# A change to a kernel

A Trainium2 kernel in raw Bass. Each change is traced through the code before it is run; then its result is given, and at the end why.

## The inputs

From the reference program:

~~~python
D_MODEL = 1024
BATCH = 1
SEQ = 1024
DEPTH = 1
CHUNK = 64
GMLP_BLOCK = 128
GMLP_WIDTH = D_MODEL
GMLP_GROUPS = 8
GMLP_GROUP_DIM = GMLP_WIDTH // GMLP_GROUPS
CONV_WIDTH = D_MODEL
CONV_K = 3
PEER_HEADS = 8
PEER_KEY_DIM = 256
PEER_HALF = PEER_KEY_DIM // 2
PEER_N_KEYS = 128
PEER_N_EXPERTS = PEER_N_KEYS * PEER_N_KEYS
PEER_TOPK = 16
PEER_TOKEN_BLOCK = 128
IN_COLS = 2 * GMLP_WIDTH + 3 * CONV_WIDTH + 2 * D_MODEL
DEEPNORM_ALPHA = (2.0 * DEPTH) ** 0.25
DEEPNORM_BETA = (8.0 * DEPTH) ** -0.25
LN_EPS = 1e-5
kernel_name = "hybrid_gmlp_shortconv_peer_deepnorm_adaln"
_drawn_inputs = setup_inputs
def setup_inputs(seed: int = 0) -> dict:
    key = jax.random.key(seed)
    ks = jax.random.split(key, 24)
    nrm = lambda k, shape, s: jax.random.normal(k, shape, jnp.float32) * s
    L, D = DEPTH, D_MODEL
    gate_bias = jnp.concatenate([jnp.zeros((2 * D,)), jnp.ones((D,))] * 2)
    return {
        "x": nrm(ks[0], (BATCH, SEQ, D), 1.0),
        "c": nrm(ks[1], (BATCH, D), 1.0),
        "w_cond": nrm(ks[2], (L, D, 6 * D), 0.5 * D ** -0.5),
        "b_cond": gate_bias[None] + nrm(ks[3], (L, 6 * D), 0.02),
        "w_in": nrm(ks[4], (L, D, IN_COLS), D ** -0.5),
        "gmlp_ln_g": 1.0 + nrm(ks[5], (L, GMLP_WIDTH), 0.05),
        "gmlp_ln_b": nrm(ks[6], (L, GMLP_WIDTH), 0.02),
        "w_spatial": nrm(ks[7], (L, GMLP_GROUPS, GMLP_BLOCK, GMLP_BLOCK), GMLP_BLOCK ** -0.5),
        "b_spatial": 1.0 + nrm(ks[8], (L, GMLP_GROUPS, GMLP_BLOCK), 0.1),
        "conv_w": nrm(ks[9], (L, CONV_K, CONV_WIDTH), CONV_K ** -0.5),
        "p_a": nrm(ks[10], (L, GMLP_WIDTH, D), DEEPNORM_BETA * GMLP_WIDTH ** -0.5),
        "p_b": nrm(ks[11], (L, CONV_WIDTH, D), DEEPNORM_BETA * CONV_WIDTH ** -0.5),
        "w_o": nrm(ks[12], (L, D, D), DEEPNORM_BETA * D ** -0.5),
        "ln1_g": 1.0 + nrm(ks[13], (L, D), 0.05),
        "ln1_b": nrm(ks[14], (L, D), 0.02),
        "w_q_peer": nrm(ks[15], (L, D, PEER_HEADS * PEER_KEY_DIM), D ** -0.5),
        "sub_keys": nrm(ks[16], (L, PEER_HEADS, 2, PEER_N_KEYS, PEER_HALF), PEER_HALF ** -0.5),
        "expert_u": nrm(ks[17], (L, PEER_N_EXPERTS, D), D ** -0.5),
        "expert_v": nrm(ks[18], (L, PEER_N_EXPERTS, D), DEEPNORM_BETA),
        "ln2_g": 1.0 + nrm(ks[19], (L, D), 0.05),
        "ln2_b": nrm(ks[20], (L, D), 0.02),
    }
def setup_inputs(seed=0):
    import zlib
    import numpy as np
    out = dict(_drawn_inputs(seed))
    spreads = {}
    factors = {'gmlp_ln_b': 4.299, 'ln2_b': 2.951}
    for name, (base, spread) in spreads.items():
        noise = np.random.default_rng([zlib.crc32(name.encode()), seed]).standard_normal(out[name].shape)
        drawn = base * np.exp(spread * noise) if base else spread * noise
        out[name] = __import__('jax').numpy.asarray(drawn.astype(out[name].dtype))
    for name, factor in factors.items():
        out[name] = (out[name] * factor).astype(out[name].dtype)
    return out
~~~

## The kernel

This version passes the check below. Parts that the changes do not touch are left out, as marked.

~~~python
from contextlib import ExitStack
import numpy as np
import concourse.bass as bass
from concourse import mybir
ALU = mybir.AluOpType
ACT = mybir.ActivationFunctionType
F32 = mybir.dt.float32
F16 = mybir.dt.float16
U32 = mybir.dt.uint32
I32 = mybir.dt.int32
AX_X = mybir.AxisListType.X
P = 128
D = 1024
S = 1024
KD = D // P
NB = S // P
GROUPS = 8
HEADS = 8
NKEYS = 128
TOPK = 16
HT = 512
UC = 256
ALPHA = 2.0 ** 0.25
EPS = 1e-5
WS = 256.0
AS = 16.0
DESCALE = 1.0 / (WS * AS)
GS = 4096.0
LOWEST = -3.0e38
NCOND = 6 * D // UC
N_V, N_CONV, N_U, N_MERGE, N_O = 4, 12, 4, 16, 4
U_V = 0
U_CONV = U_V + N_V
U_U = U_CONV + N_CONV
U_MERGE = U_U + N_U
U_O = U_MERGE + N_MERGE
U_Q = U_O + N_O
NGRP = 32
U_TAIL = U_Q + 2 * HEADS
U_SPREAD = U_TAIL + 2
N_SPREAD = 16
EARLY = (HEADS + 2 + N_SPREAD) // 2
U_VE = U_SPREAD + N_SPREAD
U_LATE = U_VE + 2 * EARLY
T_V = 0
T_CONV = T_V + 8 * N_V
T_U = T_CONV + 4 * N_CONV
T_MERGE = T_U + 4 * N_U
T_O = T_MERGE + 4 * N_MERGE
T_Q = T_O + 8 * N_O
T_TAIL = T_Q + 8 * HEADS
T_SPREAD = T_TAIL + 8
T_LATE = T_SPREAD + 4 * N_SPREAD
COND1 = 2 * D // UC
A_HT = COND1
A_COND2 = A_HT + 16
A_MIX = NCOND + 16
A_H2T = A_MIX + 16
A_IDX = A_H2T + 16
A_END = A_IDX + 6
E_CONV = 1
E_U = E_CONV + 8
E_MERGE = E_U + 4
E_END = E_MERGE + 8
def trunk_layer(nc, x, c_col, w_cond, b_cond, w_front, ln_g, ln_b, w_spat, b_spat, conv_w,
                ln1_g, ln1_b, keys_t, u_units, expert_v, ln2_g, ln2_b, out):
    with ExitStack() as ctx:
        def sb(name, shape, dt=F32):
            return ctx.enter_context(nc.sbuf_tensor(name, shape, dt))
        def sem(name):
            return ctx.enter_context(nc.semaphore(name))
# ... lines 72 to 74 left out
        h_hi = sb("h_hi", [P, KD, S], F16)
        h_lo = sb("h_lo", [P, KD, S], F16)
        R1 = sb("R1", [P, 8192])
        R2 = sb("R2", [P, 8192])
        R3 = sb("R3", [P, 8192 + 2052 + 2048 + 2048])
        par = sb("par", [P, 3, D])
        ring = sb("ring", [P, 4, HT])
        ident = sb("ident", [P, P])
        iota_i = sb("iota_i", [P, P], I32)
        iota16b = sb("iota16b", [P, P], F16)
        iota_f = sb("iota_f", [P, TOPK])
        cw = sb("cw", [P, KD, 3])
        ccol = sb("ccol", [P, KD])
# ... lines 88 to 94 left out
        unread = sb("unread", [P, 1])
        def view(region, at, n, dt=F32):
            v = region[:, at:at + n]
            return v.bitcast(dt) if dt != F32 else v
        def v3(ap, a):
            return ap.rearrange("p (a b) -> p a b", a=a)
        xt = v3(view(R1, 0, 8192), NB)
# ... lines 102 to 137 left out
        i1_all = view(R3, 10244, 1024).rearrange("p (b h k) -> p b h k", b=NB, h=HEADS)
        i2_all = view(R3, 11268, 1024).rearrange("p (b h k) -> p b h k", b=NB, h=HEADS)
        s_all = view(R3, 12292, 1024).rearrange("p (b h k) -> p b h k", b=NB, h=HEADS)
        i1_t = view(R3, 0, 1024)
        i2_t = view(R3, 1024, 1024)
        g_t = view(R3, 2048, 1024)
        glo_t = view(R3, 3072, 1024)
        g16 = view(R3, 4096, 512, F16)
        oh = view(R3, 4608, 4 * 768, F16).rearrange("p (r t c k) -> p r t c k", r=4, t=4, c=3)
        gbuf = [view(R2, 4096 * i, 4096).rearrange("p (k t) -> p k t", t=32) for i in range(2)]
        A_t = v3(view(R2, 0, 4096), 4)
        G_t = view(R2, 4096, 4096).rearrange("p (n j t) -> p n j t", n=32, j=4)
# ... lines 150 to 153 left out
        psU = [ctx.enter_context(nc.psum_tensor(f"psU{i}", [P, 512], F32)) for i in range(4)]
        psX = [ctx.enter_context(nc.psum_tensor(f"psX{i}", [P, 512], F32)) for i in range(4)]
        a_dram = nc.dram_tensor("a_dram", [EARLY, P, 4, S], F32).ap()
        mod_dram = nc.dram_tensor("mod_dram", [1, 6 * D], F32).ap()
        g_dram = nc.dram_tensor("g_dram", [NGRP, P, 32, P], F32).ap()
# ... lines 159 to 170 left out
        a_stored = [sem(f"a_stored{r}") for r in range(4)]
# ... lines 172 to 190 left out
        aux_free = sem("aux_free")
# ... lines 192 to 197 left out
        s_shift = sem("s_shift")
        s_exp = sem("s_exp")
        gate_ready = sem("gate_ready")
        oh_ready = sem("oh_ready")
        g_ready = sem("g_ready")
        g_free = sem("g_free")
        a_free = sem("a_free")
# ... lines 205 to 210 left out
        def wait(eng, s, value):
            if not isinstance(value, int) or value > 0:
                eng.wait_ge(s, value)
        def front_units(rows):
            return w_front[rows].rearrange("p k n -> p (k n)")
        @block.sync
        def _(sp):
# ... lines 218 to 238 left out
            def load_front(n, u):
                sp.wait_ge(lo_done, n - 1)
                sp.dma_start(stage[:, u, :], front_units(n)).then_inc(stage_in[u], 16)
            def load_pairs(first, last):
                with sp.Fori(first // 2, last // 2) as i:
                    for u in range(2):
                        load_front(i * 2 + u, u)
# ... lines 246 to 260 left out
            load_pairs(U_O + 2, U_O + 4)
            def load_u(n, e, p):
                sp.wait_ge(lo_done, n - 1)
                sp.dma_start(stage[:, p, :], u_units[e]).then_inc(stage_in[p], 16)
            def load_v(n, g, half):
                sp.wait_ge(lo_done, n - 1)
                sp.dma_start(stage[:, half, :].rearrange("p (j d) -> p j d", j=4),
                             expert_v[g][:, :, half * HT:half * HT + HT]).then_inc(stage_in[half], 16)
            def load_q(n, h):
                sp.wait_ge(lo_done, n - 1)
                sp.dma_start(stage[:, 0, :], front_units(h + U_Q)).then_inc(stage_in[0], 16)
            def load_gates(g):
                sp.dma_start(G_t, g_dram[g].rearrange("p n (j t) -> p n j t", j=4)).then_inc(g_in, 16)
# ... lines 274 to 277 left out
            with sp.Fori(1, HEADS) as h:
                load_q(h * 2 + U_Q, h)
                load_u(h * 2 + (U_Q + 1), h, 1)
            for k in range(5):
                load_u(U_TAIL + k, HEADS + k, k % 2)
            def spread_unit(b4, n, load):
                for b in range(2):
                    sp.wait_ge(g_free, b4 * 8 + 8 * (b + 1))
                    sp.dma_start(g_dram[:, :, b4 + b, :].rearrange("g p n -> p g n"),
                                 gbuf[b].rearrange("p (g j) t -> p g (j t)", g=NGRP)).then_inc(g_stored[b], 16)
                load(n)
            with sp.Fori(0, 6) as i:
                for u in range(2):
                    spread_unit(i * 4 + 2 * u, i * 2 + (U_SPREAD + 3 + u),
                                lambda n: load_u(n, i * 2 + (HEADS + 5 + u), (1 + u) % 2))
            spread_unit(24, U_VE - 1, lambda n: load_u(n, 2 * EARLY - 1, 1))
            spread_unit(26, U_VE, lambda n: load_v(n, 0, 0))
            spread_unit(28, U_VE + 1, lambda n: load_v(n, 0, 1))
            spread_unit(30, U_VE + 2, lambda n: load_v(n, 1, 0))
            for b in range(2):
                sp.wait_ge(g_stored[b], 16 * 16)
            for r in range(4):
                sp.wait_ge(a_stored[r], 16 * 2 * EARLY)
            sp.dma_start(A_t, a_dram[0]).then_inc(a_in, 16)
            load_gates(0)
            def next_early(c):
                sp.wait_ge(a_free, c + 1)
                sp.dma_start(A_t, a_dram[c + 1]).then_inc(a_in, 16)
                sp.wait_ge(g_used, c + 1)
                load_gates(c + 1)
                load_v(c * 2 + (U_VE + 3), c + 1, 1)
# ... lines 309 to 312 left out
            load_u(U_LATE, 2 * EARLY, 0)
            sp.wait_ge(g_used, EARLY)
            load_gates(EARLY)
            load_u(U_LATE + 1, 2 * EARLY + 1, 1)
            sp.wait_ge(sc_ready, 4 * HEADS)
            sp.dma_start(par[:, 0, :], mod_dram[0, 5 * D:6 * D].partition_broadcast(P)).then_inc(par_in, 16)
            sp.dma_start(par[:, 1, :], ln2_g.partition_broadcast(P)).then_inc(par_in, 16)
            sp.dma_start(par[:, 2, :], ln2_b.partition_broadcast(P)).then_inc(par_in, 16)
            with sp.Fori(0, NGRP - 1 - EARLY) as i:
                for half in range(2):
                    load_u(i * 4 + (U_LATE + 2 + half), i * 2 + (2 * EARLY + 2 + half), half)
                for half in range(2):
                    load_v(i * 4 + (U_LATE + 4 + half), i + EARLY, half)
                sp.wait_ge(g_used, i + (EARLY + 1))
                load_gates(i + (EARLY + 1))
            for half in range(2):
                load_v(4 * NGRP + U_Q + HEADS - 2 + half, NGRP - 1, half)
            for b in range(NB):
                sp.wait_ge(y_ready, b + 1)
                sp.dma_start(out[b * P:(b + 1) * P, :], xt[:, b, :]).then_inc(out_stored, 16)
            sp.wait_ge(out_stored, 16 * NB)
        @block.gpsimd
        def _(pool):
            pool.memset(ident[:, :], 0.0).then_inc(zeroed, 1)
            pool.wait_ge(zeroed, 1)
            pool.affine_select(out=ident[:, :], in_=ident[:, :], compare_op=ALU.not_equal, fill=1.0, base=0,
                               pattern=[[-1, P]], channel_multiplier=1).then_inc(ident_ready, 1)
            pool.iota(iota_i[:, :], pattern=[[1, P]], base=0, channel_multiplier=0).then_inc(ident_ready, 1)
            pool.wait_ge(consts_in, 16 * 5)
            pool.wait_ge(ident_ready, 2)
            pool.memset(ws_t[64:P, :, 0:64], 0.0).then_inc(mask_ready, 1)
            def store_acts(t, g, half):
                for r in range(4):
                    pool.wait_ge(tile_free, t + (r + 1))
                    pool.dma_start(a_dram[g, :, 2 * half + r // 2, (r % 2) * HT:(r % 2 + 1) * HT],
                                   ring[:, r, :]).then_inc(a_stored[r], 16)
            with pool.Fori(0, HEADS // 2) as i:
                for half in range(2):
# ... lines 351 to 360 left out
        def _(act):
            def make_hi(p, pair):
                act.wait_ge(stage_in[p], pair * 16 + 16 * (COND1 // 2 + 1))
                nc.scalar.activation(w_hi[:, p, :], stage[:, p, :], ACT.Copy, scale=WS).then_inc(hi_done, 1)
            def evacuate(t, dst, src, func=ACT.Copy, scale=DESCALE):
                act.wait_ge(tile_ready, t + 1)
                nc.scalar.activation(dst, src, func, scale=scale).then_inc(tile_free, 1)
            def root(k, blocks=slice(0, NB)):
                act.wait_ge(var_ready, k + 1)
                nc.scalar.activation(std[:, blocks], vare[:, blocks], ACT.Sqrt).then_inc(std_ready, 1)
            def feature_unit(t, dst, func=ACT.Copy, scale=DESCALE):
                for j in range(2):
                    for half in range(2):
                        evacuate(t + (2 * j + half), dst[:, j, half * HT:(half + 1) * HT],
                                 psU[2 * j + half][:, :], func, scale)
            def h_hi_tiles(first, done):
                for a in range(16):
                    k, half = a % 8, a // 8
                    act.wait_ge(aux_free, first + a + 1)
                    nc.scalar.activation(h_hi[:, k, half * HT:(half + 1) * HT], ring[:, a % 4, :],
                                         ACT.Copy).then_inc(th_ready, 1)
# ... lines 382 to 418 left out
            h_hi_tiles(A_H2T, 16)
            def early_acts(t, e):
                for r in range(4):
                    wait(act, a_stored[r], e * 16)
                    evacuate(t + r, ring[:, r, :], psU[r][:, :], ACT.Gelu_apprx_tanh)
            def heads(i):
                for q in range(2):
                    h = i * 2 + q
                    wait(act, sc_ready, i * 8 + 4 * (q - 1))
                    feature_unit(i * 16 + (T_Q + 8 * q), qb[q])
                    make_hi(0, h + (U_Q + 2) // 2)
                    wait(act, sc_used, h - 1)
                    for t in range(4):
                        act.wait_ge(sc_ready, i * 8 + (4 * q + t + 1))
                        nc.scalar.activation(sc[q][:, 2 * t:2 * t + 2, :, :].rearrange("p b h k -> p (b h k)"),
                                             psX[t][:, :], ACT.Copy).then_inc(sc_free, 1)
                    early_acts(i * 16 + (T_Q + 8 * q + 4), h)
                    make_hi(1, h + (U_Q + 2) // 2)
            heads(0)
            with act.Fori(1, HEADS // 2) as i:
                heads(i)
            early_acts(T_TAIL, HEADS)
            make_hi(0, (U_TAIL + 2) // 2)
            act.wait_ge(s_shift, 1)
            s_flat = s_all.rearrange("p b h k -> p (b h k)")
            nc.scalar.activation(s_flat, s_flat, ACT.Exp).then_inc(s_exp, 1)
            early_acts(T_TAIL + 4, HEADS + 1)
            make_hi(1, (U_TAIL + 2) // 2)
            def collect(i):
                for u in range(2):
                    e = i * 2 + (HEADS + 2 + u)
                    for r in range(4):
                        wait(act, a_stored[r], e * 16)
                        evacuate(i * 8 + (T_SPREAD + 4 * u + r), ring[:, r, :], psU[r][:, :], ACT.Gelu_apprx_tanh)
                        b = r // 2
                        if r % 2 == 0:
                            wait(act, g_stored[b], i * 32 + 16 * u)
                        for q in range(4):
                            act.wait_ge(g_ready, i * 32 + (16 * u + 4 * r + q + 1))
                            at = 16 * (r % 2) + 4 * q
                            nc.scalar.activation(gbuf[b][:, :, at:at + 4],
                                                 psX[q][:, :].rearrange("p (t k) -> p k t", t=4),
                                                 ACT.Copy, scale=1.0 / GS).then_inc(g_free, 1)
                    make_hi(u, i + (U_SPREAD + 2) // 2)
            collect(0)
            with act.Fori(1, N_SPREAD // 2) as i:
                collect(i)
            def after_v(first, c, pair):
                for half in range(2):
                    act.wait_ge(v_ready, c * 16 + 8 * (half + 1))
                    make_hi(half, pair)
            with act.Fori(0, EARLY) as c:
                after_v(0, c, c + (U_VE + 2) // 2)
            def late_acts(t, g, pair):
                act.wait_ge(a_free, g)
                for half in range(2):
                    feature_unit(t + 4 * half, A_t[:, 2 * half:2 * half + 2, :], ACT.Gelu_apprx_tanh)
                    make_hi(half, pair)
            late_acts(T_LATE, EARLY, (U_LATE + 2) // 2)
            with act.Fori(0, NGRP - 1 - EARLY) as i:
                late_acts(i * 8 + (T_LATE + 8), i + (EARLY + 1), i * 2 + (U_LATE + 4) // 2)
                after_v(0, i + EARLY, i * 2 + (U_LATE + 6) // 2)
            for b in range(NB):
                root(5 + b, slice(b, b + 1))
        @block.vector
        def _(dve):
            V = nc.vector
            count = [0]
            base = [0]
            def step(ins):
                count[0] += 1
                return ins.then_inc(dve_step, 1)
            def settle():
                dve.wait_ge(dve_step, base[0] + count[0])
            def repeat(first, last, steps, body):
                start = count[0]
                with dve.Fori(first, last) as i:
                    base[0] = i * steps + (start - first * steps)
                    count[0] = 0
                    body(i)
                    assert count[0] == steps, (body, count[0])
                base[0] = 0
                count[0] = start + steps * (last - first)
            def make_lo(n, p):
                dve.wait_ge(hi_done, n + 1)
                V.scalar_tensor_tensor(w_lo[:, p, :], stage[:, p, :], WS, w_hi[:, p, :],
                                       ALU.mult, ALU.subtract).then_inc(lo_done, 1)
            def split(hi, lo, src, scale, done):
                step(V.tensor_scalar(hi, src, scale, None, ALU.mult))
                settle()
                V.scalar_tensor_tensor(lo, src, scale, hi, ALU.mult, ALU.subtract).then_inc(done, 1)
            def statistics(src, blocks=range(NB)):
                for b in blocks:
                    for half in range(2):
                        step(V.bn_stats(stats[:, b, half, :], src[:, b, half * HT:(half + 1) * HT]))
                settle()
                aggregate(blocks, 2)
            def aggregate(blocks, parts):
                for b in blocks:
                    step(V.bn_aggr(mv[:, b, :], stats[:, b, 0:parts, :]))
                settle()
                at = slice(blocks[0], blocks[-1] + 1)
                V.tensor_scalar(vare[:, at], mv[:, at, 1], EPS, None, ALU.add).then_inc(var_ready, 1)
            def normalise(k, dst, src, done, blocks=range(NB)):
                dve.wait_ge(std_ready, k + 1)
                at = slice(blocks[0], blocks[-1] + 1)
                step(V.reciprocal(rstd[:, at], std[:, at]))
                settle()
                for b in blocks:
                    ins = V.tensor_scalar(dst[:, b, :], src[:, b, :], mv[:, b, 0:1], rstd[:, b:b + 1],
                                          ALU.subtract, ALU.mult)
                    if done is None or b != blocks[-1]:
                        step(ins)
                    else:
                        ins.then_inc(done, 1)
            def row(ap, blocks=NB):
                return ap.unsqueeze(1).to_broadcast([P, blocks, ap.shape[1]])
            def split_h(first, before, shift, scale):
                for a in range(16 + 2):
                    if a < 16:
# ... lines 539 to 541 left out
                        V.tensor_scalar(ring[:, a % 4, :], psX[a % 4][:, :], cols[:, scale, k:k + 1],
                                        cols[:, shift, k:k + 1], ALU.mult, ALU.add).then_inc(aux_free, 1)
                    if a >= 2:
                        k, half = (a - 2) % 8, (a - 2) // 8
                        dve.wait_ge(th_ready, before + a - 1)
                        at = slice(half * HT, (half + 1) * HT)
                        V.tensor_tensor(h_lo[:, k, at], ring[:, (a - 2) % 4, :], h_hi[:, k, at],
                                        ALU.subtract).then_inc(h_split, 1)
            def columns(kind, start):
                settle()
                step(V.tensor_tensor(diag, mod[:, start * D:(start + 2) * D].rearrange("p (a b) -> p a b", b=P),
                                     ident[:, :].unsqueeze(1).to_broadcast([P, 2 * KD, P]), ALU.mult))
                settle()
                step(V.tensor_reduce(cols[:, kind:kind + 2, :].rearrange("p a k -> p (a k)"), diag, AX_X, ALU.add))
                settle()
                step(V.tensor_scalar(cols[:, kind, :], cols[:, kind, :], AS, None, ALU.mult))
                step(V.tensor_scalar(cols[:, kind + 1, :], cols[:, kind + 1, :], 1.0, AS, ALU.add, ALU.mult))
                settle()
            def cond_rows(u, a):
                dve.wait_ge(aux_ready, a + 1)
                part = mod[:, u * UC:(u + 1) * UC]
                V.tensor_tensor(part, psX[a % 4][:, 0:UC], part, ALU.add).then_inc(aux_free, 1)
            dve.wait_ge(ident_ready, 2)
            step(V.tensor_copy(iota16b[:, :], iota_i[:, :]))
            step(V.tensor_copy(iota_f[:, :], iota_i[:, 0:TOPK]))
            V.memset(evA[:, :, 0:2], 0.0).then_inc(ev_free, 1)
            dve.wait_ge(tanh_c, 1)
# ... lines 569 to 571 left out
            settle()
            V.tensor_copy(crep, cth[:, :].unsqueeze(2).to_broadcast([P, KD, P])).then_inc(crep_ready, 1)
            dve.wait_ge(x_in, 16)
            statistics(xt)
            normalise(0, xt, xt, norm_ready)
            dve.wait_ge(b_cond_in[0], 16)
            for u in range(COND1):
                cond_rows(u, u)
            dve.wait_ge(aux_free, COND1)
            columns(0, 0)
            split_h(A_HT, 0, 0, 1)
# ... lines 583 to 609 left out
                    def weight(j, tap):
                        return cw[:, bass.ds(qc + j, 1), tap:tap + 1].rearrange("p a b -> p (a b)")
# ... lines 612 to 690 left out
            def alone():
                V.memset(unread[:, :], 0.0)
# ... lines 693 to 725 left out
                    def slot(dst):
                        return dst[:, :, bass.ds(h, 1), :].rearrange("p b h k -> p b (h k)")
# ... lines 728 to 749 left out
            step(V.tensor_copy(rsum, s3[:, :, 0]))
            settle()
            V.tensor_tensor(s3, s3, rsum.unsqueeze(2).to_broadcast(rows3), ALU.subtract).then_inc(s_shift, 1)
            dve.wait_ge(s_exp, 1)
            step(V.tensor_reduce(rsum, s3, AX_X, ALU.add))
            settle()
            step(V.reciprocal(rinv, rsum))
            settle()
            V.tensor_tensor(s3, s3, rinv.unsqueeze(2).to_broadcast(rows3), ALU.mult).then_inc(gate_ready, 1)
            make_lo(U_SPREAD, 0)
            for a in range(6):
                kind, half = a // 2, a % 2
                at = slice(half * HT, (half + 1) * HT)
                dve.wait_ge(aux_ready, A_IDX + a + 1)
                if kind < 2:
                    V.tensor_copy((i1_t, i2_t)[kind][:, at], psX[a % 4][:, :]).then_inc(aux_free, 1)
                else:
                    V.tensor_scalar(g_t[:, at], psX[a % 4][:, :], GS, None, ALU.mult).then_inc(aux_free, 1)
            dve.wait_ge(aux_free, A_END)
            step(V.tensor_copy(g16, g_t))
            settle()
            step(V.tensor_tensor(glo_t, g_t, g16, ALU.subtract))
            settle()
            def onehots(i):
                for u in range(2):
                    for q in range(16):
                        if q == 4:
                            make_lo(i * 2 + (U_SPREAD + u + 1), (u + 1) % 2)
                        wait(dve, g_ready, i * 32 + (16 * u + q - 3))
                        for t in range(4):
                            def col(a):
                                return a[:, bass.ds(i * 128 + (64 * u + 4 * q + t), 1)]
                            V.tensor_scalar(oh[:, q % 4, t, 0, :], iota16b[:, :], col(i1_t), None, ALU.is_equal)
                            V.tensor_scalar(oh[:, q % 4, t, 1, :], iota16b[:, :], col(i2_t), col(g_t),
                                            ALU.is_equal, ALU.mult)
                            ins = V.tensor_scalar(oh[:, q % 4, t, 2, :], iota16b[:, :], col(i2_t), col(glo_t),
                                                  ALU.is_equal, ALU.mult)
                        ins.then_inc(oh_ready, 1)
            onehots(0)
            with dve.Fori(1, N_SPREAD // 2) as i:
                onehots(i)
            dve.wait_ge(g_ready, 256)
            step(V.memset(R3[:, 4096:4096 + 8192], 0.0))
            make_lo(U_VE + 1, 1)
            settle()
            def coefficients(g, p):
                def product(j):
                    if j == 0:
                        dve.wait_ge(g_in, g * 16 + 16)
                    a = A_t[:, j, :].rearrange("p (n t) -> p n t", n=32)
                    ins = V.scalar_tensor_tensor(a, a, AS, G_t[:, :, j, :], ALU.mult, ALU.mult)
                    if j < 3:
                        step(ins)
                    else:
                        ins.then_inc(g_used, 1)
                def hi():
                    dve.wait_ge(g_used, g + 1)
                    settle()
                    step(V.tensor_scalar(c_hi[p], A_t, 1.0, None, ALU.mult))
                def lo():
                    settle()
                    V.tensor_tensor(c_lo[p], A_t, c_hi[p], ALU.subtract).then_inc(a_free, 1)
                return [lambda j=j: product(j) for j in range(4)] + [hi, lo]
            def gather_out(c, n, between=()):
                between = list(between)
                for half in range(2):
                    for b in range(NB):
                        dve.wait_ge(v_ready, c * 16 + (8 * half + b + 1))
                        dst = acc[:, b, half * HT:(half + 1) * HT]
                        V.tensor_tensor(dst, psX[b % 4][:, :], dst, ALU.add).then_inc(v_free, 1)
                        if between:
                            between.pop(0)()
                    make_lo(n + half, half)
            def early(g, p):
                def start():
                    dve.wait_ge(a_in, g * 16 + 32)
                pieces = coefficients(g + 1, 1 - p)
                first = pieces[0]
                pieces[0] = lambda: (start(), first())
                gather_out(g, g * 2 + (U_VE + 2), pieces)
            def late(g, p, n, t):
                dve.wait_ge(tile_free, t)
                for piece in coefficients(g, p):
                    piece()
                make_lo(n, 0)
                make_lo(n + 1, 1)
                gather_out(g, n + 2)
            dve.wait_ge(a_in, 16)
            for piece in coefficients(0, 0):
                piece()
            def early_pair(i):
                for p in range(2):
                    early(i * 2 + p, p)
            repeat(0, (EARLY - 1) // 2, 8, early_pair)
# ... lines 844 to 846 left out
            def late_pair(i):
                for k in range(2):
                    late(i * 2 + (EARLY + k), (EARLY + k) % 2, i * 8 + (U_LATE + 4 + 4 * k),
                         i * 16 + (T_LATE + 8 * (k + 1)))
            repeat(0, (NGRP - 1 - EARLY) // 2, 8, late_pair)
            dve.wait_ge(tile_free, T_LATE + 8 * (NGRP - EARLY))
            for piece in coefficients(NGRP - 1, (NGRP - 1) % 2):
                piece()
            dve.wait_ge(par_in, 16 * 6)
            def finish(b):
                normalise(5 + b, xt, xt, y_norm, range(b, b + 1))
            for half in range(2):
                for b in range(NB):
                    dve.wait_ge(v_ready, 16 * (NGRP - 1) + 8 * half + b + 1)
                    dst = acc[:, b, half * HT:(half + 1) * HT]
                    V.tensor_tensor(dst, psX[b % 4][:, :], dst, ALU.add).then_inc(v_free, 1)
                    if half:
                        dve.wait_ge(v_free, 16 * (NGRP - 1) + 8 * half + b + 1)
                        step(V.scalar_tensor_tensor(acc[:, b, :], acc[:, b, :], DESCALE, par[:, 0, :], ALU.mult, ALU.mult))
                        settle()
# ... lines 867 to 873 left out
        def _(pe):
            mm = nc.tensor.matmul
            def aux_tile(a):
                wait(pe, aux_free, a - 3)
                return psX[a % 4]
            def product(ps, lhs, rhs, chunks):
                n = len(chunks)
                for s, k in enumerate(chunks):
                    mm(ps, lhs[0](k), rhs[0](k), start=(s == 0), stop=False)
                    mm(ps, lhs[0](k), rhs[1](k), start=False, stop=False)
                    last = mm(ps, lhs[1](k), rhs[0](k), start=False, stop=(s == n - 1))
                return last
            def w_unit(p, columns):
                return [w[:, p, :].rearrange("p (k n) -> p k n", n=columns) for w in (w_hi, w_lo)]
            def feature_unit(n, p, t, hi, lo, between=None):
                pe.wait_ge(lo_done, n + 1)
                w = w_unit(p, UC)
                for j in range(2):
                    for half in range(2):
                        r = 2 * j + half
                        wait(pe, tile_free, t + (r - 3))
                        product(psU[r][:, :],
                                [lambda k, s=s: w[s][:, k, j * P:(j + 1) * P] for s in range(2)],
                                [lambda k, s=s: (hi, lo)[s][:, k, half * HT:(half + 1) * HT] for s in range(2)],
                                range(KD)).then_inc(tile_ready, 1)
                        if between:
                            between(r)
            def token_unit(n, p, t, hi, lo):
                pe.wait_ge(lo_done, n + 1)
                w = w_unit(p, UC)
                for b in range(NB):
                    wait(pe, tile_free, t + (b - 3))
                    product(psU[b % 4][:, 0:UC],
                            [lambda k, s=s: (hi, lo)[s][:, k, b * P:(b + 1) * P] for s in range(2)],
                            [lambda k, s=s: w[s][:, k, :] for s in range(2)],
                            range(KD)).then_inc(tile_ready, 1)
            def transposes(first, src, half):
                for k in range(KD):
                    ps = aux_tile(first + 8 * half + k)
                    for b in range(4):
                        ins = nc.tensor.transpose(ps[:, b * P:(b + 1) * P], src[:, 4 * half + b, k * P:(k + 1) * P],
                                                  ident[:, :])
                    ins.then_inc(aux_ready, 1)
            def cond_unit(w, a):
                w = w.rearrange("p (k n) -> p k n", k=KD)
                ps = aux_tile(a)
                for k in range(KD):
                    ins = mm(ps[:, 0:UC], crep[:, k, :], w[:, k, :], start=(k == 0), stop=(k == KD - 1))
                ins.then_inc(aux_ready, 1)
# ... lines 923 to 963 left out
            def heads(i):
                for q in range(2):
                    feature_unit(i * 4 + (U_Q + 2 * q), 0, i * 16 + (T_Q + 8 * q), h_hi, h_lo)
                    pe.wait_ge(tile_free, i * 16 + (T_Q + 8 * q + 4))
                    for t in range(4):
                        wait(pe, sc_free, i * 8 + (4 * (q - 1) + t + 1))
                        for m in range(4):
                            b, half = 2 * t + m // 2, m % 2
                            keys = keys_sb[:, bass.ds(i * 4 + (2 * q + half), 1), :].rearrange("p a k -> p (a k)")
                            ins = mm(psX[t][:, m * P:(m + 1) * P], qb[q][:, half, b * P:(b + 1) * P], keys,
                                     start=True, stop=True)
                        ins.then_inc(sc_ready, 1)
                    feature_unit(i * 4 + (U_Q + 2 * q + 1), 1, i * 16 + (T_Q + 8 * q + 4), h_hi, h_lo)
            heads(0)
            with pe.Fori(1, HEADS // 2) as i:
                heads(i)
            for p in range(2):
                feature_unit(U_TAIL + p, p, T_TAIL + 4 * p, h_hi, h_lo)
            pe.wait_ge(gate_ready, 1)
            pe.wait_ge(sc_free, 4 * HEADS)
            for a in range(6):
                kind, half = a // 2, a % 2
                ps = aux_tile(A_IDX + a)
                src = (i1_all, i2_all, s_all)[kind].rearrange("p b h k -> p b (h k)")
                for b in range(4):
                    ins = nc.tensor.transpose(ps[:, b * P:(b + 1) * P], src[:, 4 * half + b, :], ident[:, :])
                ins.then_inc(aux_ready, 1)
            pe.wait_ge(aux_free, A_END)
            def spread(i):
                for u in range(2):
                    def gates(r):
                        for q in range(4):
                            at = 16 * u + 4 * r + q
                            wait(pe, g_free, i * 32 + (at - 3))
                            pe.wait_ge(oh_ready, i * 32 + (at + 1))
                            for t in range(4):
                                mm(psX[q][:, t * P:(t + 1) * P], oh[:, q, t, 0, :], oh[:, q, t, 1, :],
                                   start=True, stop=False)
                                ins = mm(psX[q][:, t * P:(t + 1) * P], oh[:, q, t, 0, :], oh[:, q, t, 2, :],
                                         start=False, stop=True)
                            ins.then_inc(g_ready, 1)
                    feature_unit(i * 2 + (U_SPREAD + u), u, i * 8 + (T_SPREAD + 4 * u), h_hi, h_lo, gates)
            spread(0)
            with pe.Fori(1, N_SPREAD // 2) as i:
                spread(i)
            pe.wait_ge(g_free, 256)
            def expert_out(n, c, p, first=False):
                pe.wait_ge(a_free, c + 1)
                for half in range(2):
                    pe.wait_ge(lo_done, n + (half + 1))
                    w = w_unit(half, HT)
                    for b in range(NB):
                        if not (first and half == 0 and b < 4):
                            pe.wait_ge(v_free, c * 16 + (8 * half + b - 3))
                        product(psX[b % 4][:, :],
                                [lambda k, s=s: (c_hi, c_lo)[s][p][:, k, b * P:(b + 1) * P] for s in range(2)],
                                [lambda k, s=s: w[s][:, k, :] for s in range(2)],
                                range(4)).then_inc(v_ready, 1)
            def expert_in(n, t):
                for half in range(2):
                    feature_unit(n + half, half, t + 4 * half, h_hi, h_lo)
# ... lines 1025 to 1030 left out
                for k in range(2):
                    expert_in(i * 8 + (U_LATE + 2 + 4 * k), i * 16 + (T_LATE + 8 * (k + 1)))
                    expert_out(i * 8 + (U_LATE + 4 + 4 * k), i * 2 + (EARLY + k), (EARLY + k) % 2)
            expert_out(4 * NGRP + U_Q + HEADS - 2, NGRP - 1, (NGRP - 1) % 2)
def _unit_columns(w):
    return w.reshape(KD, P, -1, UC).transpose(2, 1, 0, 3)
def kernel(**inputs):
    import concourse.bacc as _bacc
    from concourse.bass_utils import run_bass_kernel_spmd as _run
    a = {k: np.asarray(v) for k, v in inputs.items()}
    w_in = _unit_columns(a["w_in"][0])
    part = {name: w_in[4 * i:4 * i + 4] for i, name in enumerate(("u", "v", "gB", "gC", "z", "ga", "gb"))}
    pa, pb = _unit_columns(a["p_a"][0]), _unit_columns(a["p_b"][0])
    order = list(part["v"])
    for q in range(4):
        order += [part["z"][q], part["gC"][q], part["gB"][q]]
    order += list(part["u"])
    for q in range(4):
        order += [pa[q], part["ga"][q], pb[q], part["gb"][q]]
    order += list(_unit_columns(a["w_o"][0])) + list(_unit_columns(a["w_q_peer"][0]))
    arrays = {
        "x": a["x"][0],
        "c_col": a["c"].reshape(KD, P).T,
        "w_cond": _unit_columns(a["w_cond"][0]).reshape(NCOND, P, 2048),
        "b_cond": a["b_cond"][0],
        "w_front": np.stack(order),
        "ln_g": a["gmlp_ln_g"][0],
        "ln_b": a["gmlp_ln_b"][0],
        "w_spat": a["w_spatial"][0].transpose(2, 0, 1),
        "b_spat": a["b_spatial"][0].reshape(-1),
        "conv_w": a["conv_w"][0].reshape(3, KD, P).transpose(2, 1, 0),
        "ln1_g": a["ln1_g"][0],
        "ln1_b": a["ln1_b"][0],
        "keys_t": a["sub_keys"][0].reshape(2 * HEADS, NKEYS, P).transpose(2, 0, 1),
        "u_units": a["expert_u"][0].reshape(P, NGRP, 2, 2, KD, P).transpose(1, 2, 5, 4, 3, 0).reshape(2 * NGRP, P, 2048),
        "expert_v": a["expert_v"][0],
        "ln2_g": a["ln2_g"][0],
        "ln2_b": a["ln2_b"][0],
    }
    nc = _bacc.Bacc("TRN2", target_bir_lowering=False, num_devices=1)
    arrays = {"in_" + k: np.ascontiguousarray(v) for k, v in arrays.items()}
    args = [nc.dram_tensor(k, v.shape, mybir.dt.from_np(v.dtype), kind="ExternalInput").ap() for k, v in arrays.items()]
    names = [k[3:] for k in arrays]
    args[names.index("expert_v")] = args[names.index("expert_v")].rearrange("(p g j) d -> g p j d", p=P, j=4)
    out = nc.dram_tensor("out", (S, D), F32, kind="ExternalOutput").ap()
    trunk_layer(nc, *args, out)
    r = _run(nc, [arrays], core_ids=[0])
    return r.results[0]["out"].reshape(1, S, D)
~~~

## The check

Each version is built for the chip and then run in the instruction-level simulator with its race detector on. The run must end, and the outputs must be finite and agree with the reference within bounds. A version can fail by a data race, a semaphore race, a deadlock, NaN or inf, wrong values, a read of memory that it has not written, or a refusal by the build. The simulator fills memory that was never written with NaN and refuses most reads of bytes that still belong to an earlier tile.

## Change 1, to the kernel above

~~~diff
--- before.py
+++ after.py
@@ -36,11 +36,12 @@
 U_O = U_MERGE + N_MERGE
 U_Q = U_O + N_O
 NGRP = 32
+N_TAIL, N_SPREAD, N_POST = 4, 16, 2
 U_TAIL = U_Q + 2 * HEADS
-U_SPREAD = U_TAIL + 2
-N_SPREAD = 16
-EARLY = (HEADS + 2 + N_SPREAD) // 2
-U_VE = U_SPREAD + N_SPREAD
+U_SPREAD = U_TAIL + N_TAIL
+U_POST = U_SPREAD + N_SPREAD
+EARLY = (HEADS + N_TAIL + N_SPREAD + N_POST) // 2
+U_VE = U_POST + N_POST
 U_LATE = U_VE + 2 * EARLY
 T_V = 0
 T_CONV = T_V + 8 * N_V
@@ -49,8 +50,10 @@
 T_O = T_MERGE + 4 * N_MERGE
 T_Q = T_O + 8 * N_O
 T_TAIL = T_Q + 8 * HEADS
-T_SPREAD = T_TAIL + 8
-T_LATE = T_SPREAD + 4 * N_SPREAD
+T_SPREAD = T_TAIL + 4 * N_TAIL
+T_POST = T_SPREAD + 4 * N_SPREAD
+T_LATE = T_POST + 4 * N_POST
+U_LAST = U_LATE + 2 + 4 * (NGRP - 1 - EARLY)
 COND1 = 2 * D // UC
 A_HT = COND1
 A_COND2 = A_HT + 16
@@ -81,7 +84,6 @@
         ring = sb("ring", [P, 4, HT])
         ident = sb("ident", [P, P])
         iota_i = sb("iota_i", [P, P], I32)
-        iota16b = sb("iota16b", [P, P], F16)
         iota_f = sb("iota_f", [P, TOPK])
         cw = sb("cw", [P, KD, 3])
         ccol = sb("ccol", [P, KD])
@@ -138,12 +140,12 @@
         i1_all = view(R3, 10244, 1024).rearrange("p (b h k) -> p b h k", b=NB, h=HEADS)
         i2_all = view(R3, 11268, 1024).rearrange("p (b h k) -> p b h k", b=NB, h=HEADS)
         s_all = view(R3, 12292, 1024).rearrange("p (b h k) -> p b h k", b=NB, h=HEADS)
-        i1_t = view(R3, 0, 1024)
-        i2_t = view(R3, 1024, 1024)
+        keys_t16 = v3(view(R3, 0, 1024, F16), 2)
+        gates16 = v3(view(R3, 1024, 1024, F16), 2)
         g_t = view(R3, 2048, 1024)
-        glo_t = view(R3, 3072, 1024)
-        g16 = view(R3, 4096, 512, F16)
-        oh = view(R3, 4608, 4 * 768, F16).rearrange("p (r t c k) -> p r t c k", r=4, t=4, c=3)
+        iota_k4 = v3(view(R3, 3072, 256, F16), P)
+        oh_keys = view(R3, 3328, 4 * 512, F16).rearrange("p (r c k t) -> p r c k t", r=4, c=2, t=4)
+        oh_gate = view(R3, 5376, 4 * 512, F16).rearrange("p (r c k t) -> p r c k t", r=4, c=2, t=4)
         gbuf = [view(R2, 4096 * i, 4096).rearrange("p (k t) -> p k t", t=32) for i in range(2)]
         A_t = v3(view(R2, 0, 4096), 4)
         G_t = view(R2, 4096, 4096).rearrange("p (n j t) -> p n j t", n=32, j=4)
@@ -198,6 +200,7 @@
         s_shift = sem("s_shift")
         s_exp = sem("s_exp")
         gate_ready = sem("gate_ready")
+        oh_keys_ready = sem("oh_keys_ready")
         oh_ready = sem("oh_ready")
         g_ready = sem("g_ready")
         g_free = sem("g_free")
@@ -278,7 +281,7 @@
             with sp.Fori(1, HEADS) as h:
                 load_q(h * 2 + U_Q, h)
                 load_u(h * 2 + (U_Q + 1), h, 1)
-            for k in range(5):
+            for k in range(N_TAIL + 3):
                 load_u(U_TAIL + k, HEADS + k, k % 2)
             def spread_unit(b4, n, load):
                 for b in range(2):
@@ -289,17 +292,20 @@
             with sp.Fori(0, 6) as i:
                 for u in range(2):
                     spread_unit(i * 4 + 2 * u, i * 2 + (U_SPREAD + 3 + u),
-                                lambda n: load_u(n, i * 2 + (HEADS + 5 + u), (1 + u) % 2))
-            spread_unit(24, U_VE - 1, lambda n: load_u(n, 2 * EARLY - 1, 1))
-            spread_unit(26, U_VE, lambda n: load_v(n, 0, 0))
-            spread_unit(28, U_VE + 1, lambda n: load_v(n, 0, 1))
-            spread_unit(30, U_VE + 2, lambda n: load_v(n, 1, 0))
+                                lambda n: load_u(n, i * 2 + (HEADS + N_TAIL + 3 + u), (1 + u) % 2))
+            for k in range(3):
+                spread_unit(24 + 2 * k, U_POST - 1 + k, lambda n: load_u(n, 2 * EARLY - 3 + k, (1 + k) % 2))
+            spread_unit(30, U_VE, lambda n: load_v(n, 0, 0))
             for b in range(2):
                 sp.wait_ge(g_stored[b], 16 * 16)
             for r in range(4):
-                sp.wait_ge(a_stored[r], 16 * 2 * EARLY)
+                sp.wait_ge(a_stored[r], 16 * 2)
             sp.dma_start(A_t, a_dram[0]).then_inc(a_in, 16)
             load_gates(0)
+            load_v(U_VE + 1, 0, 1)
+            load_v(U_VE + 2, 1, 0)
+            for r in range(4):
+                sp.wait_ge(a_stored[r], 16 * 2 * EARLY)
             def next_early(c):
                 sp.wait_ge(a_free, c + 1)
                 sp.dma_start(A_t, a_dram[c + 1]).then_inc(a_in, 16)
@@ -326,7 +332,7 @@
                 sp.wait_ge(g_used, i + (EARLY + 1))
                 load_gates(i + (EARLY + 1))
             for half in range(2):
-                load_v(4 * NGRP + U_Q + HEADS - 2 + half, NGRP - 1, half)
+                load_v(U_LAST + half, NGRP - 1, half)
             for b in range(NB):
                 sp.wait_ge(y_ready, b + 1)
                 sp.dma_start(out[b * P:(b + 1) * P, :], xt[:, b, :]).then_inc(out_stored, 16)
@@ -437,16 +443,18 @@
             heads(0)
             with act.Fori(1, HEADS // 2) as i:
                 heads(i)
-            early_acts(T_TAIL, HEADS)
-            make_hi(0, (U_TAIL + 2) // 2)
+            for k in range(2):
+                early_acts(T_TAIL + 4 * k, HEADS + k)
+                make_hi(k, (U_TAIL + 2) // 2)
             act.wait_ge(s_shift, 1)
             s_flat = s_all.rearrange("p b h k -> p (b h k)")
             nc.scalar.activation(s_flat, s_flat, ACT.Exp).then_inc(s_exp, 1)
-            early_acts(T_TAIL + 4, HEADS + 1)
-            make_hi(1, (U_TAIL + 2) // 2)
+            for k in range(2, N_TAIL):
+                early_acts(T_TAIL + 4 * k, HEADS + k)
+                make_hi(k % 2, (U_TAIL + k + 2) // 2)
             def collect(i):
                 for u in range(2):
-                    e = i * 2 + (HEADS + 2 + u)
+                    e = i * 2 + (HEADS + N_TAIL + u)
                     for r in range(4):
                         wait(act, a_stored[r], e * 16)
                         evacuate(i * 8 + (T_SPREAD + 4 * u + r), ring[:, r, :], psU[r][:, :], ACT.Gelu_apprx_tanh)
@@ -463,12 +471,15 @@
             collect(0)
             with act.Fori(1, N_SPREAD // 2) as i:
                 collect(i)
-            def after_v(first, c, pair):
+            for k in range(N_POST):
+                early_acts(T_POST + 4 * k, HEADS + N_TAIL + N_SPREAD + k)
+                make_hi(k, (U_POST + 2) // 2)
+            def after_v(c, pair):
                 for half in range(2):
                     act.wait_ge(v_ready, c * 16 + 8 * (half + 1))
                     make_hi(half, pair)
             with act.Fori(0, EARLY) as c:
-                after_v(0, c, c + (U_VE + 2) // 2)
+                after_v(c, c + (U_VE + 2) // 2)
             def late_acts(t, g, pair):
                 act.wait_ge(a_free, g)
                 for half in range(2):
@@ -477,7 +488,7 @@
             late_acts(T_LATE, EARLY, (U_LATE + 2) // 2)
             with act.Fori(0, NGRP - 1 - EARLY) as i:
                 late_acts(i * 8 + (T_LATE + 8), i + (EARLY + 1), i * 2 + (U_LATE + 4) // 2)
-                after_v(0, i + EARLY, i * 2 + (U_LATE + 6) // 2)
+                after_v(i + EARLY, i * 2 + (U_LATE + 6) // 2)
             for b in range(NB):
                 root(5 + b, slice(b, b + 1))
         @block.vector
@@ -562,7 +573,6 @@
                 part = mod[:, u * UC:(u + 1) * UC]
                 V.tensor_tensor(part, psX[a % 4][:, 0:UC], part, ALU.add).then_inc(aux_free, 1)
             dve.wait_ge(ident_ready, 2)
-            step(V.tensor_copy(iota16b[:, :], iota_i[:, :]))
             step(V.tensor_copy(iota_f[:, :], iota_i[:, 0:TOPK]))
             V.memset(evA[:, :, 0:2], 0.0).then_inc(ev_free, 1)
             dve.wait_ge(tanh_c, 1)
@@ -756,42 +766,49 @@
             step(V.reciprocal(rinv, rsum))
             settle()
             V.tensor_tensor(s3, s3, rinv.unsqueeze(2).to_broadcast(rows3), ALU.mult).then_inc(gate_ready, 1)
-            make_lo(U_SPREAD, 0)
+            for k in range(2, N_TAIL):
+                make_lo(U_TAIL + k + 1, (k + 1) % 2)
+            step(V.tensor_copy(iota_k4, iota_i[:, :].unsqueeze(2).to_broadcast([P, P, 4])))
             for a in range(6):
                 kind, half = a // 2, a % 2
                 at = slice(half * HT, (half + 1) * HT)
                 dve.wait_ge(aux_ready, A_IDX + a + 1)
                 if kind < 2:
-                    V.tensor_copy((i1_t, i2_t)[kind][:, at], psX[a % 4][:, :]).then_inc(aux_free, 1)
+                    V.tensor_copy(keys_t16[:, kind, at], psX[a % 4][:, :]).then_inc(aux_free, 1)
                 else:
                     V.tensor_scalar(g_t[:, at], psX[a % 4][:, :], GS, None, ALU.mult).then_inc(aux_free, 1)
             dve.wait_ge(aux_free, A_END)
-            step(V.tensor_copy(g16, g_t))
-            settle()
-            step(V.tensor_tensor(glo_t, g_t, g16, ALU.subtract))
+            step(V.tensor_copy(gates16[:, 0, :], g_t))
+            settle()
+            step(V.tensor_tensor(gates16[:, 1, :], g_t, gates16[:, 0, :], ALU.subtract))
             settle()
             def onehots(i):
+                def tokens(src, u, q):
+                    at = src[:, :, bass.ds(i * 128 + (64 * u + 4 * q), 4)]
+                    return at.unsqueeze(2).to_broadcast([P, 2, P, 4])
+                def gate(u, q):
+                    dve.wait_ge(oh_keys_ready, i * 32 + (16 * u + q + 1))
+                    both = oh_keys[:, q % 4, 1:2, :, :].to_broadcast([P, 2, P, 4])
+                    V.tensor_tensor(oh_gate[:, q % 4, :, :, :], both, tokens(gates16, u, q), ALU.mult).then_inc(oh_ready, 1)
                 for u in range(2):
                     for q in range(16):
                         if q == 4:
                             make_lo(i * 2 + (U_SPREAD + u + 1), (u + 1) % 2)
                         wait(dve, g_ready, i * 32 + (16 * u + q - 3))
-                        for t in range(4):
-                            def col(a):
-                                return a[:, bass.ds(i * 128 + (64 * u + 4 * q + t), 1)]
-                            V.tensor_scalar(oh[:, q % 4, t, 0, :], iota16b[:, :], col(i1_t), None, ALU.is_equal)
-                            V.tensor_scalar(oh[:, q % 4, t, 1, :], iota16b[:, :], col(i2_t), col(g_t),
-                                            ALU.is_equal, ALU.mult)
-                            ins = V.tensor_scalar(oh[:, q % 4, t, 2, :], iota16b[:, :], col(i2_t), col(glo_t),
-                                                  ALU.is_equal, ALU.mult)
-                        ins.then_inc(oh_ready, 1)
+                        keys = iota_k4.unsqueeze(1).to_broadcast([P, 2, P, 4])
+                        V.tensor_tensor(oh_keys[:, q % 4, :, :, :], keys, tokens(keys_t16, u, q),
+                                        ALU.is_equal).then_inc(oh_keys_ready, 1)
+                        if q:
+                            gate(u, q - 1)
+                    gate(u, 15)
             onehots(0)
             with dve.Fori(1, N_SPREAD // 2) as i:
                 onehots(i)
+            make_lo(U_POST + 1, 1)
             dve.wait_ge(g_ready, 256)
             step(V.memset(R3[:, 4096:4096 + 8192], 0.0))
-            make_lo(U_VE + 1, 1)
-            settle()
+            settle()
+            make_lo(U_VE, 0)
             def coefficients(g, p):
                 def product(j):
                     if j == 0:
@@ -837,6 +854,7 @@
             dve.wait_ge(a_in, 16)
             for piece in coefficients(0, 0):
                 piece()
+            make_lo(U_VE + 1, 1)
             def early_pair(i):
                 for p in range(2):
                     early(i * 2 + p, p)
@@ -977,8 +995,8 @@
             heads(0)
             with pe.Fori(1, HEADS // 2) as i:
                 heads(i)
-            for p in range(2):
-                feature_unit(U_TAIL + p, p, T_TAIL + 4 * p, h_hi, h_lo)
+            for k in range(N_TAIL - 1):
+                feature_unit(U_TAIL + k, k % 2, T_TAIL + 4 * k, h_hi, h_lo)
             pe.wait_ge(gate_ready, 1)
             pe.wait_ge(sc_free, 4 * HEADS)
             for a in range(6):
@@ -988,6 +1006,7 @@
                 for b in range(4):
                     ins = nc.tensor.transpose(ps[:, b * P:(b + 1) * P], src[:, 4 * half + b, :], ident[:, :])
                 ins.then_inc(aux_ready, 1)
+            feature_unit(U_SPREAD - 1, 1, T_SPREAD - 4, h_hi, h_lo)
             pe.wait_ge(aux_free, A_END)
             def spread(i):
                 for u in range(2):
@@ -997,15 +1016,16 @@
                             wait(pe, g_free, i * 32 + (at - 3))
                             pe.wait_ge(oh_ready, i * 32 + (at + 1))
                             for t in range(4):
-                                mm(psX[q][:, t * P:(t + 1) * P], oh[:, q, t, 0, :], oh[:, q, t, 1, :],
-                                   start=True, stop=False)
-                                ins = mm(psX[q][:, t * P:(t + 1) * P], oh[:, q, t, 0, :], oh[:, q, t, 2, :],
-                                         start=False, stop=True)
+                                for c in range(2):
+                                    ins = mm(psX[q][:, t * P:(t + 1) * P], oh_keys[:, q, 0, :, t],
+                                             oh_gate[:, q, c, :, t], start=(c == 0), stop=(c == 1))
                             ins.then_inc(g_ready, 1)
                     feature_unit(i * 2 + (U_SPREAD + u), u, i * 8 + (T_SPREAD + 4 * u), h_hi, h_lo, gates)
             spread(0)
             with pe.Fori(1, N_SPREAD // 2) as i:
                 spread(i)
+            for k in range(N_POST):
+                feature_unit(U_POST + k, k, T_POST + 4 * k, h_hi, h_lo)
             pe.wait_ge(g_free, 256)
             def expert_out(n, c, p, first=False):
                 pe.wait_ge(a_free, c + 1)
@@ -1031,7 +1051,7 @@
                 for k in range(2):
                     expert_in(i * 8 + (U_LATE + 2 + 4 * k), i * 16 + (T_LATE + 8 * (k + 1)))
                     expert_out(i * 8 + (U_LATE + 4 + 4 * k), i * 2 + (EARLY + k), (EARLY + k) % 2)
-            expert_out(4 * NGRP + U_Q + HEADS - 2, NGRP - 1, (NGRP - 1) % 2)
+            expert_out(U_LAST, NGRP - 1, (NGRP - 1) % 2)
 def _unit_columns(w):
     return w.reshape(KD, P, -1, UC).transpose(2, 1, 0, 3)
 def kernel(**inputs):
~~~

### Trace

1. Hunks in order.
 - Constants: N_TAIL=4 and N_POST=2 enter. U_TAIL stays 56, U_SPREAD 58→60, U_POST=76, EARLY 13→15, U_VE 74→78, U_LATE 100→108, U_LAST=174. T_TAIL stays 256, T_SPREAD=272, T_POST=336, T_LATE=344.
 - `iota16b` goes. R3 views 0..7424 are recut as keys_t16, gates16, g_t, iota_k4, oh_keys, oh_gate. Semaphore oh_keys_ready is added.
 - SP: tail, spread, post and first-V loads are renumbered, and the a_stored wait is split.
 - ACT: four tail units, two post units, new make_hi pairs.
 - DVE: make_lo calls move, and the one-hots become two tensor_tensor operations per step.
 - PE: three tail units, the transposes, a fourth tail unit, spread, two post units; the last expert_out uses U_LAST.

2. Are stage parity and load numbering contiguous? `for k in range(N_TAIL + 3)` loads 56..62, e=8..14. The spread loop loads 63..74, e=15..26, slot (1+u)%2, so 63 goes to slot 1. The k loop loads 75, 76, 77 with e=27, 28, 29 in slots 1, 0, 1. Then V units 78, 79, 80, and next_early(0) loads 81. U_LAST=108+2+4*16=174, equal to the old 128+40+8-2. The loads are gapless.

3. Is make_hi gapless? make_hi(p, pair) serves unit 2*pair+p. Heads end (h=7, pair 28) at 56, 57. Tail k=0,1 uses pair 29: 58, 59. Tail k=2,3 uses (58+2)//2=30 and (59+2)//2=30: 60, 61. collect(0) has pair 31: 62, 63; collect(7) has 38: 76, 77. Post has pair 39: 78, 79. after_v(0) has 40: 80, 81. No unit is skipped.

4. Is make_lo gapless? Old version: `make_lo(U_SPREAD, 0)` made 58, onehots(0) made 59 and 60, the last trip 74, then `make_lo(U_VE + 1, 1)` made 75, then gather_out from 76. The final wait `pe.wait_ge(lo_done, n + (half + 1))` at n=174, half=1 asks for 176 increments, exactly units 0..175. So with printed 58 onwards, the unprinted lines of the old version account for 0..57 up to this point.
 New version: `for k in range(2, N_TAIL): make_lo(U_TAIL + k + 1, (k + 1) % 2)` gives k=2: 59 in slot 1, and k=3: 60 in slot 0. onehots makes i*2+61+u: 61, 62, ..., 76. Then 77 (U_POST+1), 78, 79, and gather_out at 80. Unit 58 is in none of them; the line that made it is removed.

5. Could unprinted lines supply 58? Parts of rank and merge are left out. The diff's offset is +10 both after the iota16b hunk and at this one, so nothing between them was edited. A line that made 58 there would have made it twice in the old version; the later waits on `lo_done` would then pass one unit early, before that unit's low part is known written, and the old version passes the check. Only an expression whose count follows U_SPREAD or EARLY could differ; nothing printed suggests one.

6. First trips with 58 missing. After 57, lo_done is 58. PE `feature_unit(U_TAIL + 2)` waits for 59. DVE, after gate_ready, runs make_lo(59,1), which waits hi_done 60. ACT reaches that after evacuating unit 57, and load 59 needs only lo_done 58. lo_done becomes 59, so unit 58 starts with w_hi[0] of 58 but w_lo[0] still of 56. That correction term is wrong, though finite. make_lo(60,0) waits hi_done 61, after unit 58 is evacuated, so no read is overtaken.

7. Does the short count stall soon? After make_lo(m) the count is m, not m+1. PE unit n therefore starts after make_lo(n+1), and load n after make_lo(n-1). Unit 60 waits 61: make_lo(61) sits at q==4 of onehots(0), before `wait(dve, g_ready, ... q - 3)`, so it is reached. Unit 61 waits 62, met at u=1, q=4, where hi 62 follows unit 60. Middle trip i=4, u=0: unit 68 waits 69, met at q=4. Unit 77 waits 78, met by make_lo(U_VE,0) after the memset. expert_out(78) waits 79 (made after coefficients(0)); its second half waits 80, made by gather_out(0,80) after eight v_ready. Progress continues.

8. The last trip. late_pair has i=7, k=1: n=56+112+4=172, so it makes 172, 173 and gather_out makes 174, 175. lo_done ends at 175. `expert_out(U_LAST, ...)` half 0 waits 175 and runs. Half 1 waits 176, and no make_lo remains. DVE then waits v_ready 16*31+9=505 in its final loop, PE never gives it, and y_ready and the out stores stop. This is a hang.

9. Remaining places. R3: keys_t16 0..1024, gates16 1024..2048, g_t 2048..3072, iota_k4 3072..3328, oh_keys 3328..5376, oh_gate 5376..7424. The transposes' sources start at 10244, so there is no overlap, and the memset from 4096 waits for g_ready 256.

10. Is the one-hot ring ordered? Reuse of oh_keys slot q%4 waits g_ready for the step four back, whose matmuls read both oh_keys and oh_gate. gate waits oh_keys_ready i*32+16u+q+1, satisfying the DVE warning that issue order is not visibility. gates16 is settled before onehots; iota_k4 is covered by the same settle. Values 0..127 are exact in fp16.

11. PSUM: each of the four t columns does start then stop before the next start. The Trainium skill's PSUM page says a start clears the bank's bits but not the data, so finished columns stay intact.

12. a_stored: ACT waits e*16 before refilling ring r, so only one store per semaphore is in flight, and 32 means groups 0 and 1 landed. a_dram[0] is complete. The pool store loop is partly left out and is not judged.

13. Weighing. The certain fault in the printed lines is the missing make_lo of unit 58. It first feeds unit 58 a stale low part, then leaves lo_done one short, so the PE's last half waits for ever. No output comparison is reached, so the hang is expected to be reported. The only doubt is an unseen make_lo whose count follows a changed constant.

Verdict before the run: it deadlocks (chance of passing: 14 in 100).

### Result

The version deadlocked.

~~~text
DeadlockException: Deadlock detected!
simulate(): machine quiescent with 37 timeline(s) still parked — deadlock:
  core 0 I-12362: parked on SemWait { wait: SyncWait { sync_type: semaphore, id: 137, ant_name: Some("lo_done"), wait_mode: sem_ge_imm, wait_value: Some(176), wait_reg: None }, receive_overhead_ns: 12 }
  core 0 I-1900: parked on SemWait { wait: SyncWait { sync_type: semaphore, id: 129, ant_name: Some("var_ready"), wait_mode: sem_ge_imm, wait_value: Some(6), wait_reg: None }, receive_overhead_ns: 8 }
  core 0 I-4460: parked on SemWait { wait: SyncWait { sync_type: semaphore, id: 157, ant_name: Some("v_ready"), wait_mode: sem_ge_imm, wait_value: Some(505), wait_reg: None }, receive_overhead_ns: 7 }
[cut]
~~~

## Trying a fix

Steps 4 and 8 already found this. `lo_done` parked at 176 is the second half of the last `expert_out`; `v_ready` 505 and `var_ready` 6 follow from it. The message is cut there. The make of unit 58 must return, before unit 59.

~~~diff
--- before.py
+++ after.py
@@ -767,5 +767,5 @@
             settle()
             V.tensor_tensor(s3, s3, rinv.unsqueeze(2).to_broadcast(rows3), ALU.mult).then_inc(gate_ready, 1)
-            for k in range(2, N_TAIL):
+            for k in range(1, N_TAIL):
                 make_lo(U_TAIL + k + 1, (k + 1) % 2)
             step(V.tensor_copy(iota_k4, iota_i[:, :].unsqueeze(2).to_broadcast([P, P, 4])))
~~~

The loop now makes 58, 59 and 60 in slots 0, 1 and 0, so the total reaches 176. Making 58 needs `hi_done` 59, which ACT gives before its `s_shift` wait; making 60 follows the evacuation of unit 58. Later waits are only met sooner. The hang stood at the last unit, so the store waits of 480 were passed, left-out pool lines included. What remains is a wrong value or a race that the hang hid. Chance of passing: 90 in 100.

The patched version passed the check.

The run confirms the loop from k = 1: the kernel ends with outputs within bounds and no race reported; the patched version was not run on a chip. It cures the fault by restoring the missing make and adds no new wait of another kind. Unit 58 on the PE still waits for the gate arithmetic, as it did in change 1, where its wait was met by the make of 59. By the same waits a `make_lo` of 58 just before `dve.wait_ge(s_exp, 1)` would also serve.

## Why change 1 failed

The deciding rule comes from the code: `lo_done` is a count, and each wait on it takes the count for a unit number, so every unit needs exactly one increment. Before the change `make_lo(U_SPREAD, 0)` kept that, because `U_SPREAD` was `U_TAIL + 2`, the first unit after the two tail units. The same arithmetic would hang a chip (not run).

The trace in hindsight. The forecast was right, by the right cause. Step 4 decided it, by listing the units made and finding one absent; step 8 carried the count to the last wait. Step 12 has one false clause, that 32 means groups 0 and 1: the two stores that 32 counts on each `a_stored[r]` are the two halves of group 0, since the full count is `16 * 2 * EARLY` for EARLY groups; its conclusion that `a_dram[0]` is complete stands.

Step 5 rested on left-out lines: an unseen `make_lo` could have supplied the unit. The result closes that doubt, since the count ended short. Step 7's claim of progress is borne out by the wait at the last unit. Step 6's stale `w_lo` follows from the code, but no output comparison was reached, so its numerical effect is not run. Step 12 left the pool stores partly unjudged; the patched version leaves those lines alone and passes.

To carry over. When units are inserted into a numbered pipeline whose waits count increments, list every unit number each producer call makes across the changed constants; one skipped unit can let all later waits pass a step late and stall only at the last.
